# A change to a kernel

A Trainium2 kernel in raw Bass. Each change is traced through the code before it is run; then its result is given, and at the end why.

## The inputs

From the reference program:

~~~python
D_MODEL = 1024
BATCH = 1
SEQ = 128
DEPTH = 2
DEC_BATCH = 1
DEC_SEQ = 256
PAST_LEN = 128
GRID_W = 64
A_WIDTH = D_MODEL // 4
B_WIDTH = D_MODEL // 4
C_WIDTH = D_MODEL // 2
MIX_WIDTH = A_WIDTH + B_WIDTH + C_WIDTH
N_HEADS_ATTN = 8
HEAD_DIM = C_WIDTH // N_HEADS_ATTN
POOL_WINDOWS = (2, 4, 8, 16)
N_POOL_GROUPS = 4
POOL_GROUP_C = B_WIDTH // N_POOL_GROUPS
NA_ROWS_MAX = 8
NA_COLS = 16
NA_QB = NA_COLS
NA_KB = 2 * NA_COLS
PEER_HEADS = 8
PEER_KEYS = 128
PEER_EXPERTS = PEER_KEYS * PEER_KEYS
PEER_TOPK = 16
PEER_QDIM = 256
PEER_HALF = PEER_QDIM // 2
PEER_CHUNK = 128
IN_COLS = 3 * A_WIDTH + B_WIDTH + 3 * C_WIDTH
IN_SPLITS = [A_WIDTH, 2 * A_WIDTH, 3 * A_WIDTH, 3 * A_WIDTH + B_WIDTH,
             3 * A_WIDTH + B_WIDTH + C_WIDTH, 3 * A_WIDTH + B_WIDTH + 2 * C_WIDTH]
N_MOD = 6
EPS = 1e-6
NEG_INF = -1e30
kernel_name = 'hybrid_conv_pool_natten_peer_diffusion_step'
_drawn_inputs = setup_inputs
def setup_inputs(seed: int = 0) -> dict:
    key = jax.random.key(seed)
    ks = jax.random.split(key, 21)
    nrm = jax.random.normal
    f32 = jnp.float32
    D = D_MODEL
    return {
        'x_prompt': nrm(ks[0], (BATCH, SEQ, D), f32),
        'x_sample': nrm(ks[1], (DEC_BATCH, DEC_SEQ, D), f32),
        'c': nrm(ks[2], (DEC_BATCH, D), f32),
        'cache_k': nrm(ks[3], (DEC_BATCH, DEPTH, N_HEADS_ATTN, PAST_LEN, HEAD_DIM), f32),
        'cache_v': nrm(ks[4], (DEC_BATCH, DEPTH, N_HEADS_ATTN, PAST_LEN, HEAD_DIM), f32),
        'c_ctx': nrm(ks[5], (D,), f32),
        'norm1_g': 1.0 + 0.1 * nrm(ks[6], (DEPTH, D), f32),
        'norm2_g': 1.0 + 0.1 * nrm(ks[7], (DEPTH, D), f32),
        'w_ada': nrm(ks[8], (DEPTH, D, N_MOD * D), f32) * (0.5 * D ** -0.5),
        'b_ada': 0.02 * nrm(ks[9], (DEPTH, N_MOD * D), f32),
        'w_in': nrm(ks[10], (DEPTH, D, IN_COLS), f32) * D ** -0.5,
        'conv_w': nrm(ks[11], (DEPTH, 3, A_WIDTH), f32) * 3 ** -0.5,
        'pool_w': nrm(ks[12], (DEPTH, N_POOL_GROUPS, POOL_GROUP_C, POOL_GROUP_C), f32) * POOL_GROUP_C ** -0.5,
        'pool_scale': 1.0 + 0.1 * nrm(ks[13], (DEPTH, B_WIDTH), f32),
        'rpb': 0.1 * nrm(ks[14], (DEPTH, N_HEADS_ATTN, 2 * NA_ROWS_MAX - 1, 2 * NA_COLS - 1), f32),
        'w_out': nrm(ks[15], (DEPTH, MIX_WIDTH, D), f32) * MIX_WIDTH ** -0.5,
        'peer_wq': nrm(ks[16], (DEPTH, D, PEER_HEADS * PEER_QDIM), f32) * D ** -0.5,
        'peer_subkeys': nrm(ks[17], (DEPTH, PEER_HEADS, 2, PEER_KEYS, PEER_HALF), f32) * PEER_HALF ** -0.5,
        'peer_u': nrm(ks[18], (DEPTH, PEER_EXPERTS, D), f32) * D ** -0.5,
        'peer_v': nrm(ks[19], (DEPTH, PEER_EXPERTS, D), f32) * 0.5,
        'final_g': 1.0 + 0.1 * nrm(ks[20], (D,), f32),
    }
def setup_inputs(seed=0):
    import zlib
    import numpy as np
    out = dict(_drawn_inputs(seed))
    spreads = {}
    factors = {'rpb': 7.575}
    for name, (base, spread) in spreads.items():
        noise = np.random.default_rng([zlib.crc32(name.encode()), seed]).standard_normal(out[name].shape)
        drawn = base * np.exp(spread * noise) if base else spread * noise
        out[name] = __import__('jax').numpy.asarray(drawn.astype(out[name].dtype))
    for name, factor in factors.items():
        out[name] = (out[name] * factor).astype(out[name].dtype)
    return out
~~~

## The kernel

This version passes the check below. Parts that the changes do not touch are left out, as marked.

~~~python
from contextlib import ExitStack
import numpy as np
import concourse.bass as bass
from concourse import mybir
F32 = mybir.dt.float32
F32R = mybir.dt.float32r
U32 = mybir.dt.uint32
BF16 = mybir.dt.bfloat16
ALU = mybir.AluOpType
ACT = mybir.ActivationFunctionType
AX = mybir.AxisListType
P = 128
D = 1024
KC = D // P
DEPTH = 2
TCTX, TLAT = 128, 256
T = TCTX + TLAT
TB = T // P
# ... lines 19 to 23 left out
NH, HD = 8, 64
SCALE = HD ** -0.5
GRID = 64
ROWS = TLAT // GRID
NCOLS = 16
DR, DC = 15, 31
TPW = 2 * GRID - 1
KEYS = TLAT + 128
PAD = 8
PW = T + 4 * PAD
SEG_AT = (PAD, TCTX + 3 * PAD)
PH, TOPK, NK = 8, 16, 128
HP = 2 * PH
NB = NK
G = 4
NG = NB // G
NEG = -3.0e38
ROW_ADA, ROW_G1, ROW_G2, ROW_PS, ROW_CONV, ROW_FG, NROWS = 0, 48, 56, 64, 66, 72, 80
# ... lines 42 to 50 stand in the diff
WR = 4
U_PER = NB // 2
# ... lines 53 to 58 stand in the diff
ALONE = NB - 8
ROUTE_STEPS = 15
BASE = 16512
class Signal:
    def __init__(self, nc, ctx, name, per, credit=0):
        self.sem = ctx.enter_context(nc.semaphore(name))
        self.per, self.credit = per, credit
    def at(self, l, k):
        return l * self.per + (self.credit + k)
class Chain:
    def __init__(self, eng, sig, base, per):
        self.eng, self.sem, self.base, self.per, self.n = eng, sig.sem, base, per, 0
    def then(self, ins, passed=None):
        self.n += 1
        ins.then_inc(self.sem, 1)
        self.eng.wait_ge(self.sem, self.base + self.n)
        if passed is not None:
            self.eng.sem_inc(passed.sem, 1)
    def close(self):
        assert self.n == self.per, (self.n, self.per)
def build(nc, x_prompt, x_sample, c, cache_k, cache_v, c_ctx, norm1_g, norm2_g, w_ada, b_ada, w_in, conv_w,
# ... lines 80 to 83 left out
    def at(name, shape, dtype=F32, offset=None):
        size = (2 if dtype == BF16 else 4) * int(np.prod(shape[1:]))
        if offset is None:
            offset = place[0]
            place[0] += -(-size // 32) * 32
        assert offset + size <= nc.sbuf_usable_end, (name, offset + size)
        return nc.alloc_sbuf_tensor_at(name, list(shape), dtype, offset=offset)
    cst = at("cst", [P, C_FLIP])
    x = at("x", [P, KC, T])
    h = at("h", [P, KC, T])
# ... lines 94 to 104 stand in the diff
    branch = at("branch", [P, 6, T])
    pool_in = at("pool_in", [P, 2, PW])
    pool_s = at("pool_s", [P, 2, PW])
# ... lines 108 to 111 left out
    kT = at("kT", [P, 4, T])
    vN = at("vN", [P, TB, CW])
    y = at("y", [P, KC, T])
    k_out = at("k_out", [P, CW])
    cK = at("cK", [P, CW])
    cV = at("cV", [P, CW])
    cKT = at("cKT", [P, 4, P])
# ... lines 119 to 125 stand in the diff
    place[0] = arena
    h_hi = at("h_hi", [P, KC, T], F32R)
    h_lo = at("h_lo", [P, KC, T], F32R)
    u_hi = at("u_hi", [P, 2, KC, P], F32R)
    u_lo = at("u_lo", [P, 2, KC, P], F32R)
# ... lines 131 to 162 left out
    ps = ctx.enter_context(nc.psum_tensor([P, 8, 512], F32))
    tab_dram = nc.dram_tensor("bias_scratch", (NH * DR, TPW), F32)
    gate_dram = nc.dram_tensor("gate_scratch", (NK, P, T), F32).ap()
    act_dram = nc.dram_tensor("act_scratch", (NB, P, T), F32).ap()
    ident = cst[:, C_ID:C_ID + P]
    flip = mix_cst[:, 0:P]
# ... lines 169 to 173 left out
    def S(name, per, credit=0):
        return Signal(nc, ctx, name, per, credit)
# ... lines 176 to 178 left out
    xi_evac = S("xi_evac", 0)
    c_tr = S("c_tr", 0)
    silu_rdy = S("silu_rdy", 0)
    zero_rdy = S("zero_rdy", 0)
    vec_ld = S("vec_ld", 16 * 6)
    vec_tr = S("vec_tr", 1, credit=1)
    vec_rdy = S("vec_rdy", 1)
    w_ld = [S(f"w_ld{i}", 16 * FILLS) for i in range(WR)]
# ... lines 187 to 201 stand in the diff
    kc_evac = S("kc_evac", 1)
    kv_st = S("kv_st", 32)
    cache_ld = S("cache_ld", 32)
# ... lines 205 to 215 left out
    pool_mm = S("pool_mm", 1)
    branch_rdy = S("branch_rdy", 1)
    NU = 3 * NH
# ... lines 219 to 230 stand in the diff
    pq_evac = S("pq_evac", HP, credit=2)
    sk_mm = S("sk_mm", 4)
    sk_evac = S("sk_evac", 4)
# ... lines 234 to 264 left out
    vhi_rdy = S("vhi_rdy", NV)
    vlo_rdy = S("vlo_rdy", NV, credit=4 * G)
    v_mm = S("v_mm", NV, credit=4)
# ... lines 268 to 274 stand in the diff
    dve_passed = S("dve_passed", 0)
    pool_passed = S("pool_passed", 0)
    pe_passed = S("pe_passed", 0)
    sp_passed = S("sp_passed", 0)
# ... lines 279 to 287 stand in the diff
                unit_step(i, n, False)
        for n in range(4 * G):
            unit_step(NG // 2 - 1, n, True)
    @block.sync
    def _(sp):
        sp.sem_inc(g_st.sem, g_st.credit)
        sp.dma_start(cst[:], consts[:, 0:C_FLIP]).then_inc(const_ld.sem, 16)
        for tb, src in ((0, x_prompt[0]), (1, x_sample[0, 0:P]), (2, x_sample[0, P:2 * P])):
            sp.dma_start(x_nat[:, tb], src).then_inc(x_ld.sem, 16)
        sp.dma_start(c_nat[0:KC], c_ctx.rearrange("(k p) -> k p", p=P)).then_inc(const_ld.sem, 16)
        sp.dma_start(c_nat[KC:16], c[0].rearrange("(k p) -> k p", p=P)).then_inc(const_ld.sem, 16)
        with sp.Fori(0, DEPTH) as l:
            sp.wait_ge(vec_tr.sem, vec_tr.at(l, 0))
            for row, n, src in ((ROW_ADA, 48, b_ada), (ROW_G1, 8, norm1_g), (ROW_G2, 8, norm2_g),
                                (ROW_PS, 2, pool_scale)):
                sp.dma_start(vec_nat[row:row + n], src[l].rearrange("(k p) -> k p", p=P)) \
                  .then_inc(vec_ld.sem, 16)
            sp.dma_start(vec_nat[ROW_CONV:ROW_CONV + 6], conv_w[l].rearrange("w (k p) -> (w k) p", p=P)) \
              .then_inc(vec_ld.sem, 16)
# ... lines 307 to 314 stand in the diff
                        dst = wring[:, n % WR]
                if n >= W_SK0:
                    tile = peer_subkeys[l].rearrange("h q k d -> k (h q) d")[:, (n - W_SK0) * 8:
                                                                             (n - W_SK0 + 1) * 8]
                    dst = wring[:, n % WR].rearrange("p k n -> p (k n)")[:, 0:8 * P] \
                        .rearrange("p (s d) -> p s d", s=8)
                if n < WR:
                    sp.wait_ge(vlo_rdy.sem, vlo_rdy.at(l, G * (n + 1 - WR)))
                else:
                    sp.wait_ge(w_used.sem, w_used.at(l, n + 1 - WR))
                sp.dma_start(dst, tile).then_inc(w_ld[n % WR].sem, 16)
            def load_u(n, slot):
                sp.dma_start(wring[:, slot].rearrange("p k n -> p (k n)").rearrange("p (b d) -> p b d", b=2),
                             peer_u[l, bass.ds(n * (2 * P), 2 * P)].rearrange("(b p) d -> p b d", b=2)) \
                  .then_inc(w_ld[slot].sem, 16)
            def store_gates(tb, piece):
                keys = slice(piece * (NK // PIECES), (piece + 1) * (NK // PIECES))
                sp.dma_start(gate_dram[keys, :, bass.ds(tb * P, P)].rearrange("a b t -> b a t"), g_all[:, keys]) \
                  .then_inc(g_st.sem, 16)
            for n in range(WR):
                sp.wait_ge(w_used.sem, w_used.at(l, W_PER + n + 1 - WR))
                load_u(n, n)
            def more_u(i, gates_of=None, piece=0):
                for s in range(WR):
                    sp.wait_ge(ut_mm.sem, ut_mm.at(l, 0) + (i * (4 * WR) + 4 * (s + 1 - WR)))
# ... lines 340 to 355 left out
            def load_v(g, half, slot):
                sp.dma_start(wring[:, slot].rearrange("p k n -> p (k n)").rearrange("p (b d) -> p b d", b=G),
                             peer_v[l, bass.ds(g * (G * P), G * P), half * 512:(half + 1) * 512]
                             .rearrange("(b p) d -> p b d", b=G)).then_inc(w_ld[slot].sem, 16)
            sp.wait_ge(g_st.sem, g_st.at(l, 16 * PIECES * TB))
            sp.wait_ge(act_st.sem, act_st.at(l, 16 * 2 * G))
            sp.sem_inc(sp_passed.sem, 1)
            load_ga(0, 0)
            load_ga(1, 1)
            for n in range(WR):
                sp.wait_ge(ut_mm.sem, ut_mm.at(l, 2 * NB + 4 * (n + 1 - WR)))
                load_v(n // 2, n % 2, n)
            sp.wait_ge(act_st.sem, act_st.at(l, 16 * NB))
            sp.sem_inc(sp_passed.sem, 1)
            def group_loads(g, n, ga=True):
# ... lines 371 to 373 left out
                for half in range(2):
                    slot = 2 * n + half
                    sp.wait_ge(vlo_rdy.sem, l * NV + (g * (2 * G) + (G * (half - 3) + vlo_rdy.credit)))
# ... lines 377 to 380 left out
        for tb, dst in ((0, y_prompt[0]), (1, y_sample[0, 0:P]), (2, y_sample[0, P:2 * P])):
            sp.wait_ge(fo_evac.sem, 2 * (tb + 1))
            sp.dma_start(dst, y_nat[:, tb]).then_inc(y_st.sem, 16)
        sp.wait_ge(y_st.sem, 16 * TB)
# ... lines 385 to 393 stand in the diff
            pool.wait_ge(xi_evac.sem, 2 * TB)
# ... lines 395 to 400 stand in the diff
            pool.dma_start(bias_tab[0:NH * DR, GRID - NCOLS:GRID - NCOLS + DC],
                           rpb[l].rearrange("h r c -> (h r) c")).then_inc(tab_ld.sem, 16)
            for g in range(4):
                half = slice((g % 2) * 64, (g % 2) * 64 + 64)
                pool.dma_start(pool_blk[half, g // 2, half], pool_w[l, g]).then_inc(poolw_ld.sem, 16)
# ... lines 406 to 410 left out
            pool.sem_inc(pool_passed.sem, 1)
            pool.dma_start(tab_dram.ap(), bias_tab[0:NH * DR, :]).then_inc(tab_st.sem, 16)
            pool.wait_ge(tab_st.sem, tab_st.at(l, 16))
            pool.sem_inc(pool_passed.sem, 1)
            for r in range(ROWS):
                for hd in range(NH):
                    src = bass.AP(tab_dram, (hd * DR + 7 - r) * TPW, [[1, GRID], [TPW, ROWS], [1, GRID]])
                    dst = bias[(r % 2) * GRID:(r % 2 + 1) * GRID, r // 2, hd].rearrange(
                        "p (a b) -> p a b", a=ROWS)
                    pool.dma_start(dst, src).then_inc(bias_ld.sem, 16)
            pool.wait_ge(bias_ld.sem, bias_ld.at(l, 16 * ROWS * NH))
            pool.sem_inc(pool_passed.sem, 1)
            pool.wait_ge(mix_ld.sem, mix_ld.at(l, 16))
            pool.sem_inc(pool_passed.sem, 1)
            nc.gpsimd.tensor_tensor(bias_v, bias_v, colmask.unsqueeze(1).to_broadcast([P, 2 * NH * ROWS, GRID]),
                                    ALU.add).then_inc(bias_rdy.sem, 1)
            pool.wait_ge(pj_evac.sem, pj_evac.at(l, 22))
            pool.sem_inc(pool_passed.sem, 1)
# ... lines 429 to 431 left out
            pool.sem_inc(pool_passed.sem, 1)
# ... lines 433 to 435 left out
            pool.sem_inc(pool_passed.sem, 1)
            def store_acts(first, last):
                with pool.Fori(first // 2, last // 2) as i:
                    for b in range(2):
                        pool.wait_ge(gelu_rdy.sem, l * NB + (i * 2 + (b + 1 + gelu_rdy.credit)))
                        pool.sem_inc(pool_passed.sem, 1)
                        pool.dma_start(act_dram[i * 2 + b], act_h[:, b]).then_inc(act_st.sem, 16)
                        pool.wait_ge(act_st.sem, (l * NB + (i * 2 + (b + 1))) * 16)
                        pool.sem_inc(act_free.sem, 1)
            store_acts(0, ALONE)
            pool.wait_ge(g_st.sem, g_st.at(l, 16 * PIECES * TB))
            pool.sem_inc(pool_passed.sem, 1)
            nc.gpsimd.memset(acc[:], 0.0).then_inc(acc_zero.sem, 1)
            store_acts(ALONE, NB)
    @block.tensor
# ... lines 451 to 461 stand in the diff
        for n in range(2 * TB):
            tb, half = divmod(n, 2)
            for k in range(4):
                src = x_nat[:, tb, (half * 4 + k) * P:(half * 4 + k + 1) * P]
                last = nc.tensor.transpose(ps[:, n, k * P:(k + 1) * P], src, ident)
            last.then_inc(xi_mm.sem, 1)
        with pe.Fori(0, DEPTH) as l:
            pe.wait_ge(vec_ld.sem, vec_ld.at(l, 16 * 6))
# ... lines 470 to 501 stand in the diff
                    m = 16 + (n - W_IN0 - 8) * TB + tb
                    pe.wait_ge(pj_evac.sem, pj_evac.at(l, m - 1))
                    for k in range(KC):
                        last = nc.tensor.matmul(ps[:, m % 2, 0:WCOLS], h[:, k, tb * P:(tb + 1) * P], w[:, k],
                                                start=(k == 0), stop=(k == KC - 1))
                    last.then_inc(pj_mm.sem, 1)
                pe.wait_ge(pj_mm.sem, pj_mm.at(l, m + 1))
                pe.sem_inc(w_used.sem, 1)
            pe.wait_ge(pj_evac.sem, pj_evac.at(l, 16))
# ... lines 511 to 515 left out
            pe.wait_ge(mods_rdy.sem, mods_rdy.at(l, 1))
# ... lines 517 to 520 left out
            pe.wait_ge(vec_rdy.sem, vec_rdy.at(l, 1))
# ... lines 522 to 525 left out
            pe.wait_ge(pj_evac.sem, pj_evac.at(l, 22))
            pe.wait_ge(ck_evac.sem, ck_evac.at(l, 1))
            pe.wait_ge(kc_evac.sem, kc_evac.at(l, 1))
            pe.wait_ge(branch_rdy.sem, branch_rdy.at(l, 1))
            def scores(n):
# ... lines 531 to 557 stand in the diff
                    head, b, blocks, _ = unit(m)
# ... lines 559 to 574 stand in the diff
                for k in range(4):
                    at_ = ((n % 2) * 4 + k) * P
                    last = nc.tensor.transpose(ps[:, (2, 3, 4, 7)[n], k * P:(k + 1) * P], w[:, at_:at_ + P], ident)
                last.then_inc(sk_mm.sem, 1)
                if n % 2:
                    pe.wait_ge(sk_mm.sem, sk_mm.at(l, n + 1))
                    pe.sem_inc(w_used.sem, 1)
# ... lines 582 to 590 left out
            pe.wait_ge(pq_evac.sem, pq_evac.at(l, HP))
# ... lines 592 to 594 left out
            def hidden_step(jb, s, transpose=True):
                J = l * NB + (jb * 8 + s)
                if transpose:
                    slot, b = ((s + 1) // 2) % WR, (s + 1) % 2
                    if b == 0:
                        pe.wait_ge(w_ld[slot].sem, (l * FILLS + (jb + (W_PER // WR + (s + 1) // 8 + 1))) * 16)
                    rows = wring[:, slot].rearrange("p k n -> p (k n)")
                    for hh in range(2):
                        pe.wait_ge(ulo_rdy.sem, 2 * J + (hh + 3))
                        for k in range(4):
                            at_ = b * D + (4 * hh + k) * P
# ... lines 606 to 642 left out
            def unit_step(i, n, last_units):
                M = l * NV + (i * (4 * G) + n)
                group, half, b = n // (2 * G), (n // G) % 2, n % G
                bank = 3 * half
                pe.wait_ge(vlo_rdy.sem, M + (1 + vlo_rdy.credit))
# ... lines 648 to 650 left out
                if b == 0:
                    pe.wait_ge(ac_evac.sem, l * (2 * NG) + (i * 4 + (2 * group + half + 1)))
                for tb in range(TB):
                    cols = slice(tb * P, (tb + 1) * P)
# ... lines 655 to 660 left out
            pe.sem_inc(pe_passed.sem, 1)
            output_units(pe, unit_step)
            for k in range(KC):
                pe.wait_ge(ac_evac.sem, ac_evac.at(l, 2 * NG))
                pe.wait_ge(xa_evac.sem, xa_evac.at(l, k - 1))
                for tb in range(TB):
# ... lines 667 to 674 stand in the diff
            for k in range(4):
                last = nc.tensor.transpose(ps[:, bank, k * P:(k + 1) * P], h[:, half * 4 + k, tb * P:(tb + 1) * P],
                                           ident)
            last.then_inc(fo_mm.sem, 1)
    @block.scalar
# ... lines 680 to 715 stand in the diff
                src = ps[:, m % 2, 0:T]
                if m < 6:
                    last = nc.scalar.copy(branch[:, m], src)
# ... lines 719 to 731 left out
                last.then_inc(pj_evac.sem, 1)
            act.wait_ge(kc_mm.sem, kc_mm.at(l, 1))
            nc.scalar.copy(k_out[:], ps[:, 5]).then_inc(kc_evac.sem, 1)
            act.wait_ge(ck_mm.sem, ck_mm.at(l, 1))
            nc.scalar.copy(cKT[:].rearrange("p k m -> p (k m)"), ps[:, 6]).then_inc(ck_evac.sem, 1)
            for n in range(NU + 2):
# ... lines 738 to 746 stand in the diff
                    act.wait_ge(t_mm.sem, t_mm.at(l, m + 1))
                    if m >= 2:
                        act.wait_ge(o_mm.sem, o_mm.at(l, m - 1))
                    nc.scalar.copy(prT[:, m % 2].rearrange("p k q -> p (k q)")[:, 0:cols],
                                   ps[:, 2 + m % 2, 0:cols]).then_inc(t_evac.sem, 1)
                if n >= 2:
                    m = n - 2
# ... lines 754 to 765 stand in the diff
                nc.scalar.copy(pq[:, m], ps[:, m % 2, 0:T]).then_inc(pq_evac.sem, 1)
            for n in range(4):
                act.wait_ge(sk_mm.sem, sk_mm.at(l, n + 1))
                nc.scalar.copy(skT[:, 4 * n:4 * n + 4].rearrange("p s k -> p (s k)"), ps[:, (2, 3, 4, 7)[n]]) \
# ... lines 770 to 776 left out
            def hidden_step(jb, s, transpose=True, gelu=True):
                J = l * NB + (jb * 8 + s)
                if gelu:
                    p = (s - 1) % 2
                    act.wait_ge(h_mm.sem, J + h_mm.credit)
# ... lines 782 to 784 left out
                if transpose:
                    for hh in range(2):
                        act.wait_ge(ut_mm.sem, 2 * J + (hh + 3))
                        act.wait_ge(h_mm.sem, J + h_mm.credit)
# ... lines 789 to 820 left out
            def v_hi_step(i, n, lap=0):
# ... lines 822 to 824 left out
                act.wait_ge(w_ld[tile].sem, (l * FILLS + (i + ((W_PER + U_PER) // WR + 1 + lap))) * 16)
# ... lines 826 to 828 left out
            def w_hi_step(B, at_, p):
                act.wait_ge(w32_rdy.sem, l * NB + (B + 1))
                nc.scalar.copy(w_hi[:, at_], w32[:, p]).then_inc(whi_rdy.sem, 1)
# ... lines 832 to 838 left out
            def unit_step(i, n, last_units):
                if not (last_units and n >= 4 * G - 2):
                    v_hi_step(i, n + 2, (n + 2) // (4 * G))
                if n % 2 == 0 and not (last_units and n >= 2 * G):
# ... lines 843 to 849 stand in the diff
            bank = (0, 1, 2, 3, 4, 6)[n]
            act.wait_ge(fo_mm.sem, n + 1)
            nc.scalar.copy(y_nat[:, tb, half * 512:(half + 1) * 512], ps[:, bank]).then_inc(fo_evac.sem, 1)
    @block.vector
    def _(dve):
        for sig in (xo_evac, ulo_rdy, vlo_rdy, ac_evac, xa_evac):
            dve.sem_inc(sig.sem, sig.credit)
        V = nc.vector
        def norm(N):
            ch = Chain(dve, norm_ch, N * 5, 5)
            var, std, r = norm_t[:, 0], norm_t[:, 1], norm_t[:, 2]
            dve.wait_ge(sum_mm.sem, N + 1)
            V.tensor_scalar(var, ps[:, 5, 0:T], 1.0 / D, EPS, ALU.mult, ALU.add).then_inc(var_rdy.sem, 1)
            dve.wait_ge(std_rdy.sem, N + 1)
            ch.then(V.reciprocal(r, std))
            ch.then(V.tensor_tensor(std, r, r, ALU.mult))
            ch.then(V.tensor_tensor(std, std, var, ALU.mult))
# ... lines 867 to 873 stand in the diff
                                              mods[:, gate_row + k, v:v + 1], x[:, k, seg_cols(v)],
                                              ALU.mult, ALU.add)
            last.then_inc(evac.sem, 1)
        dve.wait_ge(const_ld.sem, 48)
# ... lines 878 to 894 stand in the diff
            def tap(w, b):
                return vecs[:, ROW_CONV + 2 * w + b:ROW_CONV + 2 * w + b + 1]
            for b in range(2):
                last = V.tensor_scalar(y[:, b], conv_u[:, b], tap(1, b), None, ALU.mult)
            ch.then(last)
# ... lines 900 to 909 left out
            dve.wait_ge(pj_evac.sem, pj_evac.at(l, 8))
# ... lines 911 to 918 left out
            for v, (lo, hi) in enumerate(SEGS):
                cols = slice(SEG_AT[v], SEG_AT[v] + hi - lo)
# ... lines 921 to 923 left out
            for v, (lo, hi) in enumerate(SEGS):
                cols = slice(SEG_AT[v], SEG_AT[v] + hi - lo)
# ... lines 926 to 928 left out
            for b, bank in enumerate((4, 7)):
                last = V.tensor_scalar(y[:, 2 + b], ps[:, bank, 0:T], vecs[:, ROW_PS + b:ROW_PS + b + 1], None,
                                       ALU.mult)
            last.then_inc(branch_rdy.sem, 1)
            ch = Chain(dve, att_ch, att_ch.at(l, 0), 2 * NU)
            for n in range(NU + 1):
                if n < NU:
# ... lines 936 to 950 stand in the diff
                dve.wait_ge(xo_mm.sem, xo_mm.at(l, k + 1))
                add_gated(GT1, k % 2, k, xo_evac)
# ... lines 953 to 955 left out
            def hidden_step(jb, s):
                J = l * NB + (jb * 8 + s)
                for hh in range(2):
                    dve.wait_ge(uhi_rdy.sem, 2 * J + (hh + 3))
                    part_ = slice(4 * hh, 4 * hh + 4)
# ... lines 961 to 964 left out
            with dve.Fori(0, TB) as tb:
# ... lines 966 to 970 left out
                dve.sem_inc(dve_passed.sem, 1)
# ... lines 972 to 1103 left out
            def add_sums(i, e):
                half = e % 2
                dve.wait_ge(v_mm.sem, l * NV + (i * (4 * G) + (G * (e + 1) + v_mm.credit)))
                dve.wait_ge(ac_evac.sem, l * (2 * NG) + (i * 4 + (e + 1)))
                for tb in range(TB):
                    cols = slice(half * 512, (half + 1) * 512)
# ... lines 1110 to 1134 left out
def constants():
# ... lines 1136 to 1145 left out
    for b in range(2):
        for half in range(2):
            w = 2 ** (2 * b + half + 1)
            for lo, hi in SEGS:
                t, n = np.arange(hi - lo), hi - lo
                count = np.clip(t + w - 1 - w // 2, 0, n - 1) - np.clip(t - w // 2, 0, n - 1) + 1
# ... lines 1152 to 1173 left out
~~~

## The check

Each version is built for the chip and then run in the instruction-level simulator with its race detector on. The run must end, and the outputs must be finite and agree with the reference within bounds. A version can fail by a data race, a semaphore race, a deadlock, NaN or inf, wrong values, a read of memory that it has not written, or a refusal by the build. The simulator fills memory that was never written with NaN and refuses most reads of bytes that still belong to an earlier tile.

## Change 1, to the kernel above

~~~diff
--- before.py
+++ after.py
@@ -42,9 +42,10 @@
 SH1, SC1, GT1, SH2, SC2, GT2 = (KC * i for i in range(6))
 C_ID, C_ONE, C_IOTA, C_FLIP, C_MASK, C_RCNT = 0, 128, 256, 384, 512, 576
 NCONST = C_RCNT + 2 * T
-N_ADA, N_IN, N_OUT, N_WQ = 24, 10, 4, 8
-W_IN0 = N_ADA
-W_OUT0 = W_IN0 + N_IN
+N_ADA1, N_ADA2, N_IN, N_OUT, N_WQ = 8, 16, 10, 4, 8
+W_IN0 = N_ADA1
+W_ADA2 = W_IN0 + N_IN
+W_OUT0 = W_ADA2 + N_ADA2
 W_WQ0 = W_OUT0 + N_OUT
 W_SK0 = W_WQ0 + N_WQ
 W_PER = W_SK0 + 2
@@ -53,6 +54,7 @@
 V_PER = 2 * NG
 assert W_PER % WR == 0 and U_PER % WR == 0 and V_PER % WR == 0
 FILLS = (W_PER + U_PER + V_PER) // WR
+ADA_TURN = 18
 TOPK_STEPS, GATE_STEPS = 16, 16
 EXP_STEP = 11
 PIECES = 8
@@ -94,11 +96,10 @@
     wring = at("wring", [P, WR, KC, WCOLS])
     vec_nat = at("vec_nat", [P, P])
     vecs = at("vecs", [P, NROWS])
-    silu_c = at("silu_c", [P, KC, 2])
+    silu_c = at("silu_c", [P, KC, 32])
     mods = at("mods", [P, 6 * KC, 2])
     gs = at("gs", [P, 2, KC, 2])
-    pool_blk = at("pool_blk", [P, 2, P])
-    stat = at("stat", [P, 2, 4])
+    stat = at("stat", [P, 3, 4])
     iota4 = at("iota4", [P, P, 4], BF16)
     arena = place[0]
     x_nat = at("x_nat", [P, TB, D], offset=arena)
@@ -119,7 +120,9 @@
     bias_tab = at("bias_tab", [P, TPW])
     bias = at("bias", [P, 2, NH, TLAT])
     norm_t = at("norm_t", [P, 3, T])
-    pr = at("pr", [P, 2, KEYS])
+    pool_blk = at("pool_blk", [P, 2, P])
+    mod_raw = at("mod_raw", [P, 8 * P])
+    pr = at("pr", [P, 3, KEYS])
     prT = at("prT", [P, 2, 3, P])
     c_nat = at("c_nat", [16, P])
     mix_cst = at("mix_cst", [P, NCONST - C_FLIP])
@@ -187,15 +190,17 @@
     mix_ld = S("mix_ld", 16)
     iota_rdy = S("iota_rdy", 0)
     w_used = S("w_used", W_PER)
-    sq_rdy = S("sq_rdy", 2)
+    sq_rdy = S("sq_rdy", 2 * KC)
     sum_mm = S("sum_mm", 2)
     var_rdy = S("var_rdy", 2)
     std_rdy = S("std_rdy", 2)
-    xn_rdy = S("xn_rdy", 2)
-    h_rdy = S("h_rdy", 2)
+    xn_rdy = S("xn_rdy", 2 * 4)
+    h_rdy = S("h_rdy", 2 * 4)
     norm_ch = S("norm_ch", 2 * 5)
-    mods_rdy = S("mods_rdy", 1)
-    mods_ch = S("mods_ch", 1)
+    ada_evac = S("ada_evac", 2)
+    ada_tr = S("ada_tr", 2)
+    mods_rdy = S("mods_rdy", 2)
+    mods_ch = S("mods_ch", 2)
     pj_mm = S("pj_mm", 22)
     pj_evac = S("pj_evac", 22, credit=2)
     kc_mm = S("kc_mm", 1)
@@ -219,12 +224,12 @@
     s_mm = S("s_mm", NU)
     att_ch = S("att_ch", 2 * NU)
     nmax_rdy = S("nmax_rdy", NU)
-    exp_rdy = S("exp_rdy", NU, credit=2)
+    exp_rdy = S("exp_rdy", NU, credit=3)
     pr_rdy = S("pr_rdy", NU)
     t_mm = S("t_mm", NU)
     t_evac = S("t_evac", NU, credit=2)
     o_mm = S("o_mm", NU)
-    o_evac = S("o_evac", NU, credit=2)
+    o_evac = S("o_evac", NU, credit=1)
     xo_mm = S("xo_mm", KC)
     xo_evac = S("xo_evac", KC, credit=2)
     pq_mm = S("pq_mm", HP)
@@ -268,7 +273,7 @@
     ac_evac = S("ac_evac", 2 * NG, credit=2)
     acc_zero = S("acc_zero", 1)
     xa_mm = S("xa_mm", KC)
-    xa_evac = S("xa_evac", KC, credit=2)
+    xa_evac = S("xa_evac", KC, credit=KC)
     fo_mm = S("fo_mm", 0)
     fo_evac = S("fo_evac", 0)
     y_st = S("y_st", 0)
@@ -279,9 +284,13 @@
     block = ctx.enter_context(nc.Block())
     def seg_cols(v):
         return slice(SEGS[v][0], SEGS[v][1])
+    def ada_tile(slot):
+        return wring[:, slot].rearrange("p k n -> p (k n)").rearrange("p (k n) -> p k n", k=KC // 2)
     def unit(n):
         head, b = divmod(n, 3)
         return head, b, (3 if b else 1), slice(b * P, (b + 1) * P)
+    def s_bank(n):
+        return (0, 1, 6)[n % 3]
     def output_units(eng, unit_step):
         with eng.Fori(0, NG // 2 - 1) as i:
             for n in range(4 * G):
@@ -307,8 +316,13 @@
             sp.dma_start(vec_nat[ROW_FG:ROW_FG + 8], final_g.rearrange("(k p) -> k p", p=P)) \
               .then_inc(vec_ld.sem, 16)
             for n in range(W_PER):
-                for first, count, src in ((0, N_ADA, w_ada), (W_IN0, N_IN, w_in), (W_OUT0, N_OUT, w_out),
-                                          (W_WQ0, N_WQ, peer_wq)):
+                for first, count, ada in ((0, N_ADA1, 0), (W_ADA2, N_ADA2, N_ADA1)):
+                    if first <= n < first + count:
+                        cols, half = divmod(n - first + ada, 2)
+                        tile = w_ada[l, half * (D // 2):(half + 1) * (D // 2)].rearrange(
+                            "(k p) n -> p k n", p=P)[:, :, cols * 512:(cols + 1) * 512]
+                        dst = ada_tile(n % WR)
+                for first, count, src in ((W_IN0, N_IN, w_in), (W_OUT0, N_OUT, w_out), (W_WQ0, N_WQ, peer_wq)):
                     if first <= n < first + count:
                         tile = src[l].rearrange("(k p) n -> p k n", p=P)[:, :, (n - first) * WCOLS:
                                                                          (n - first + 1) * WCOLS]
@@ -385,9 +399,7 @@
     @block.gpsimd
     def _(pool):
         pool.sem_inc(act_free.sem, act_free.credit)
-        nc.gpsimd.memset(pool_blk[:], 0.0).then_inc(zero_rdy.sem, 1)
-        pool.wait_ge(zero_rdy.sem, 1)
-        pool.sem_inc(pool_passed.sem, 1)
+        nc.gpsimd.memset(silu_c[:], 0.0).then_inc(zero_rdy.sem, 1)
         with pool.Fori(0, DEPTH) as l:
             pool.wait_ge(xa_evac.sem, xa_evac.at(l, 0))
             pool.sem_inc(pool_passed.sem, 1)
@@ -395,6 +407,7 @@
             pool.sem_inc(pool_passed.sem, 1)
             pool.dma_start(mix_cst[:], consts[:, C_FLIP:]).then_inc(mix_ld.sem, 16)
             nc.gpsimd.memset(bias_tab[:], 0.0)
+            nc.gpsimd.memset(pool_blk[:], 0.0)
             nc.gpsimd.memset(pool_in[:], 0.0).then_inc(pad_rdy.sem, 1)
             pool.wait_ge(pad_rdy.sem, pad_rdy.at(l, 1))
             pool.sem_inc(pool_passed.sem, 1)
@@ -451,11 +464,12 @@
     def _(pe):
         for sig in (vec_tr, gq_mm, h_mm, v_mm):
             pe.sem_inc(sig.sem, sig.credit)
-        def sums(N):
-            pe.wait_ge(sq_rdy.sem, N + 1)
-            for k in range(KC):
+        def sums(N, blocks):
+            for k in blocks:
+                pe.wait_ge(sq_rdy.sem, N * KC + (k + 1))
                 last = nc.tensor.matmul(ps[:, 5, 0:T], ones, h[:, k], start=(k == 0), stop=(k == KC - 1))
-            last.then_inc(sum_mm.sem, 1)
+                if k == KC - 1:
+                    last.then_inc(sum_mm.sem, 1)
         pe.wait_ge(const_ld.sem, 48)
         pe.wait_ge(x_ld.sem, 16 * TB)
         nc.tensor.transpose(ps[:, 7, 0:16], c_nat[:], ident[0:16, 0:16]).then_inc(c_tr.sem, 1)
@@ -470,32 +484,49 @@
             pe.wait_ge(silu_rdy.sem, 1)
             nc.tensor.transpose(ps[:, 7, 0:NROWS], vec_nat[0:NROWS], ident[0:NROWS, 0:NROWS]) \
                 .then_inc(vec_tr.sem, 1)
-            sums(2 * l)
+            sums(2 * l, range(KC))
             def tile_in(n):
                 pe.wait_ge(w_ld[n % WR].sem, w_ld[n % WR].at(l, 16 * (n // WR + 1)))
                 return wring[:, n % WR]
-            for n in range(N_ADA):
-                w = tile_in(n)
-                for b in range(2):
-                    blk = 2 * n + b
-                    for k in range(KC):
-                        last = nc.tensor.matmul(ps[:, 6, 2 * blk:2 * blk + 2], w[:, k, b * P:(b + 1) * P],
-                                                silu_c[:, k], start=(k == 0), stop=(k == KC - 1))
+            def modulation(n, t, banks):
+                tile_in(n)
+                w = ada_tile(n % WR)
+                cols, half = divmod(t, 2)
+                out = slice((cols % 4) * P, (cols % 4 + 1) * P)
+                for k in range(KC // 2):
+                    for j in range(4):
+                        last = nc.tensor.matmul(ps[32 * j:32 * j + 32, banks[cols // 4], out],
+                                                silu_c[:, half * (KC // 2) + k], w[:, k, j * P:(j + 1) * P],
+                                                start=(half == 0 and k == 0),
+                                                stop=(half == 1 and k == KC // 2 - 1))
                 last.then_inc(w_used.sem, 1)
-            def column_blocks(tiles, first, mm, evac, src):
+            def modulation_turned(part_, banks):
+                pe.wait_ge(ada_evac.sem, ada_evac.at(l, part_ + 1))
+                for i, bank in enumerate(banks):
+                    for k in range(4):
+                        at_ = (4 * i + k) * P
+                        last = nc.tensor.transpose(ps[:, bank, k * P:(k + 1) * P], mod_raw[:, at_:at_ + P], ident)
+                last.then_inc(ada_tr.sem, 1)
+            for n in range(N_ADA1):
+                modulation(n, n, (6,))
+            modulation_turned(0, (6,))
+            def column_blocks(tiles, first, mm, evac, src, h_part=None, after=None):
                 for n in tiles:
                     w = tile_in(n)
                     for b in range(2):
                         m = 2 * (n - first) + b
                         pe.wait_ge(evac.sem, evac.at(l, m - 1))
                         for k in range(KC):
+                            if h_part is not None and m == 0 and k % 2 == 0:
+                                pe.wait_ge(h_rdy.sem, h_rdy.at(l, 4 * h_part + k // 2 + 1))
                             last = nc.tensor.matmul(ps[:, m % 2, 0:T], w[:, k, b * P:(b + 1) * P], src[:, k],
                                                     start=(k == 0), stop=(k == KC - 1))
                         last.then_inc(mm.sem, 1)
+                        if after is not None:
+                            after(m)
                     pe.wait_ge(mm.sem, mm.at(l, m + 1))
                     pe.sem_inc(w_used.sem, 1)
-            pe.wait_ge(h_rdy.sem, h_rdy.at(l, 1))
-            column_blocks(range(W_IN0, W_IN0 + 8), W_IN0, pj_mm, pj_evac, h)
+            column_blocks(range(W_IN0, W_IN0 + 8), W_IN0, pj_mm, pj_evac, h, h_part=0)
             for n in (W_IN0 + 8, W_IN0 + 9):
                 w = tile_in(n)
                 for tb in range(TB):
@@ -531,27 +562,33 @@
                 head, b, _, q_cols = unit(n)
                 rows = slice((head % 2) * HD, (head % 2 + 1) * HD)
                 q = qT[rows, head // 2, q_cols]
-                pe.wait_ge(exp_rdy.sem, exp_rdy.at(l, n - 1))
+                pe.wait_ge(exp_rdy.sem, exp_rdy.at(l, n - 2))
+                bank = s_bank(n)
                 if b == 0:
-                    nc.tensor.matmul(ps[:, n % 2, 0:P], q, kT[rows, head // 2, 0:TCTX], start=True, stop=True) \
+                    nc.tensor.matmul(ps[:, bank, 0:P], q, kT[rows, head // 2, 0:TCTX], start=True, stop=True) \
                         .then_inc(s_mm.sem, 1)
                 else:
-                    nc.tensor.matmul(ps[:, n % 2, 0:TLAT], flip, bias[:, b - 1, head], start=True, stop=False)
-                    nc.tensor.matmul(ps[:, n % 2, 0:TLAT], q, kT[rows, head // 2, TCTX:T], start=False, stop=True)
-                    nc.tensor.matmul(ps[:, n % 2, TLAT:KEYS], q, cKT[rows, head // 2], start=True, stop=True) \
+                    nc.tensor.matmul(ps[:, bank, 0:TLAT], flip, bias[:, b - 1, head], start=True, stop=False)
+                    nc.tensor.matmul(ps[:, bank, 0:TLAT], q, kT[rows, head // 2, TCTX:T], start=False, stop=True)
+                    nc.tensor.matmul(ps[:, bank, TLAT:KEYS], q, cKT[rows, head // 2], start=True, stop=True) \
                         .then_inc(s_mm.sem, 1)
             pe.wait_ge(bias_rdy.sem, bias_rdy.at(l, 1))
             scores(0)
+            scores(1)
             for n in range(NU + 1):
-                if n + 1 < NU:
-                    scores(n + 1)
+                if n + 2 < NU:
+                    scores(n + 2)
+                if n < N_ADA2:
+                    modulation(W_ADA2 + n, n, (4, 7))
+                if n == ADA_TURN:
+                    modulation_turned(1, (4, 7))
                 if n < NU:
                     head, b, blocks, _ = unit(n)
                     pe.wait_ge(pr_rdy.sem, pr_rdy.at(l, n + 1))
                     pe.wait_ge(t_evac.sem, t_evac.at(l, n - 1))
                     for k in range(blocks):
                         last = nc.tensor.transpose(ps[:, 2 + n % 2, k * P:(k + 1) * P],
-                                                   pr[:, n % 2, k * P:(k + 1) * P], ident)
+                                                   pr[:, n % 3, k * P:(k + 1) * P], ident)
                     last.then_inc(t_mm.sem, 1)
                 if n >= 1:
                     m = n - 1
@@ -559,16 +596,16 @@
                     pair = slice((head // 2) * P, (head // 2 + 1) * P)
                     values = [vN[:, 0, pair]] if b == 0 else [vN[:, 1, pair], vN[:, 2, pair], cV[:, pair]]
                     pe.wait_ge(t_evac.sem, t_evac.at(l, m + 1))
-                    pe.wait_ge(o_evac.sem, o_evac.at(l, m - 1))
+                    pe.wait_ge(o_evac.sem, o_evac.at(l, m))
                     for k in range(blocks):
-                        last = nc.tensor.matmul(ps[:, 5 + m % 2, 0:P], values[k], prT[:, m % 2, k],
+                        last = nc.tensor.matmul(ps[:, 5, 0:P], values[k], prT[:, m % 2, k],
                                                 start=(k == 0), stop=(k == blocks - 1))
                     last.then_inc(o_mm.sem, 1)
             pe.wait_ge(o_evac.sem, o_evac.at(l, NU))
-            column_blocks(range(W_OUT0, W_OUT0 + N_OUT), W_OUT0, xo_mm, xo_evac, y)
-            sums(2 * l + 1)
-            pe.wait_ge(h_rdy.sem, h_rdy.at(l, 2))
-            column_blocks(range(W_WQ0, W_WQ0 + N_WQ), W_WQ0, pq_mm, pq_evac, h)
+            column_blocks(range(W_OUT0, W_OUT0 + N_OUT), W_OUT0, xo_mm, xo_evac, y,
+                          after=lambda m: sums(2 * l + 1, [m - 2] if m >= 2 else []))
+            sums(2 * l + 1, (KC - 2, KC - 1))
+            column_blocks(range(W_WQ0, W_WQ0 + N_WQ), W_WQ0, pq_mm, pq_evac, h, h_part=1)
             for n in range(4):
                 tile = W_SK0 + n // 2
                 w = tile_in(tile)[:].rearrange("p k n -> p (k n)")
@@ -667,8 +704,8 @@
                     last = nc.tensor.transpose(ps[:, k % 2, tb * P:(tb + 1) * P], acc[:, tb, k * P:(k + 1) * P],
                                                ident)
                 last.then_inc(xa_mm.sem, 1)
-        sums(2 * DEPTH)
-        pe.wait_ge(h_rdy.sem, 2 * DEPTH + 1)
+        sums(2 * DEPTH, range(KC))
+        pe.wait_ge(h_rdy.sem, 4 * (2 * DEPTH + 1))
         for n in range(2 * TB):
             tb, half = divmod(n, 2)
             bank = (0, 1, 2, 3, 4, 6)[n]
@@ -680,36 +717,44 @@
     def _(act):
         for sig in (pj_evac, exp_rdy, t_evac, o_evac, pq_evac, s_next, gq_evac, gelu_rdy):
             act.sem_inc(sig.sem, sig.credit)
+        def squares(x_in, l, rise):
+            for k in range(KC):
+                act.wait_ge(x_in.sem, x_in.at(l, rise + k + 1))
+                nc.scalar.activation(h[:, k], x[:, k], ACT.Square).then_inc(sq_rdy.sem, 1)
         def norm(N, l, which):
-            nc.scalar.activation(h[:], x[:], ACT.Square).then_inc(sq_rdy.sem, 1)
             act.wait_ge(var_rdy.sem, N + 1)
             nc.scalar.activation(norm_t[:, 1], norm_t[:, 0], ACT.Sqrt).then_inc(std_rdy.sem, 1)
-            act.wait_ge(xn_rdy.sem, N + 1)
-            if which is None:
-                for k in range(KC):
+            if which is not None:
+                act.wait_ge(mods_rdy.sem, mods_rdy.at(l, which + 1))
+            for k in range(KC):
+                if k % 2 == 0:
+                    act.wait_ge(xn_rdy.sem, N * 4 + (k // 2 + 1))
+                if which is None:
                     last = nc.scalar.activation(h[:, k], h[:, k], ACT.Copy, scale=vecs[:, ROW_FG + k:ROW_FG + k + 1])
-            else:
-                act.wait_ge(mods_rdy.sem, mods_rdy.at(l, 1))
-                shift = (SH1, SH2)[which]
-                for k in range(KC):
+                else:
+                    shift = (SH1, SH2)[which]
                     for v in range(2):
                         last = nc.scalar.activation(h[:, k, seg_cols(v)], h[:, k, seg_cols(v)], ACT.Identity,
                                                     scale=gs[:, which, k, v:v + 1],
                                                     bias=mods[:, shift + k, v:v + 1])
-            last.then_inc(h_rdy.sem, 1)
+                if k % 2:
+                    last.then_inc(h_rdy.sem, 1)
         for n in range(2 * TB):
             tb, half = divmod(n, 2)
             act.wait_ge(xi_mm.sem, n + 1)
             nc.scalar.copy(x[:, half * 4:half * 4 + 4, tb * P:(tb + 1) * P],
                            ps[:, n].rearrange("p (k t) -> p k t", t=P)).then_inc(xi_evac.sem, 1)
         act.wait_ge(c_tr.sem, 1)
-        nc.scalar.activation(silu_c[:], ps[:, 7, 0:16].rearrange("p (v k) -> p k v", v=2), ACT.Silu) \
+        act.wait_ge(zero_rdy.sem, 1)
+        nc.scalar.activation(silu_c[:, :, 0:2], ps[:, 7, 0:16].rearrange("p (v k) -> p k v", v=2), ACT.Silu) \
             .then_inc(silu_rdy.sem, 1)
         with act.Fori(0, DEPTH) as l:
+            act.wait_ge(xi_evac.sem, 2 * TB)
+            squares(xa_evac, l, -KC)
             act.wait_ge(vec_tr.sem, vec_tr.at(l, 1))
             nc.scalar.copy(vecs[:], ps[:, 7, 0:NROWS]).then_inc(vec_rdy.sem, 1)
-            act.wait_ge(xi_evac.sem, 2 * TB)
-            act.wait_ge(xa_evac.sem, xa_evac.at(l, 0))
+            act.wait_ge(w_used.sem, w_used.at(l, N_ADA1))
+            nc.scalar.copy(mod_raw[:, 0:4 * P], ps[:, 6]).then_inc(ada_evac.sem, 1)
             norm(2 * l, l, 0)
             for m in range(22):
                 act.wait_ge(pj_mm.sem, pj_mm.at(l, m + 1))
@@ -738,9 +783,14 @@
                 if n < NU:
                     keys = P if unit(n)[1] == 0 else KEYS
                     act.wait_ge(nmax_rdy.sem, nmax_rdy.at(l, n + 1))
-                    nc.scalar.activation(pr[:, n % 2, 0:keys], ps[:, n % 2, 0:keys], ACT.Exp,
-                                         bias=stat[:, n % 2, 1:2], accum_out=stat[:, n % 2, 2:3]) \
+                    nc.scalar.activation(pr[:, n % 3, 0:keys], ps[:, s_bank(n), 0:keys], ACT.Exp,
+                                         bias=stat[:, n % 3, 1:2], accum_out=stat[:, n % 3, 2:3]) \
                         .then_inc(exp_rdy.sem, 1)
+                if n == ADA_TURN:
+                    act.wait_ge(w_used.sem, w_used.at(l, W_ADA2 + N_ADA2))
+                    for i, bank in enumerate((4, 7)):
+                        last = nc.scalar.copy(mod_raw[:, i * 4 * P:(i + 1) * 4 * P], ps[:, bank])
+                    last.then_inc(ada_evac.sem, 1)
                 if 1 <= n <= NU:
                     m = n - 1
                     cols = unit(m)[2] * P
@@ -754,12 +804,12 @@
                     head, _, _, q_cols = unit(m)
                     rows = slice((head % 2) * HD, (head % 2 + 1) * HD)
                     act.wait_ge(o_mm.sem, o_mm.at(l, m + 1))
-                    nc.scalar.copy(y[rows, 4 + head // 2, q_cols], ps[rows, 5 + m % 2, 0:P]) \
+                    nc.scalar.copy(y[rows, 4 + head // 2, q_cols], ps[rows, 5, 0:P]) \
                         .then_inc(o_evac.sem, 1)
-            act.wait_ge(xo_evac.sem, xo_evac.at(l, KC))
+            squares(xo_evac, l, 0)
             norm(2 * l + 1, l, 1)
             act.wait_ge(kv_st.sem, kv_st.at(l, 32))
-            act.wait_ge(h_rdy.sem, h_rdy.at(l, 2))
+            act.wait_ge(h_rdy.sem, h_rdy.at(l, 8))
             nc.scalar.copy(h_hi[:], h[:]).then_inc(hh_rdy.sem, 1)
             for m in range(HP):
                 act.wait_ge(pq_mm.sem, pq_mm.at(l, m + 1))
@@ -843,7 +893,7 @@
                     b = n // 2 + G
                     w_hi_step(i * (2 * G) + b, b % (2 * G), b % 2)
             output_units(act, unit_step)
-        act.wait_ge(xa_evac.sem, xa_evac.at(DEPTH, 0))
+        squares(xa_evac, DEPTH, -KC)
         norm(2 * DEPTH, None, None)
         for n in range(2 * TB):
             tb, half = divmod(n, 2)
@@ -867,7 +917,9 @@
             ch.then(V.tensor_scalar(std, std, -0.5, 1.5, ALU.mult, ALU.add))
             ch.then(V.tensor_tensor(r, r, std, ALU.mult))
             ch.close()
-            V.tensor_tensor(h[:], x[:], r.unsqueeze(1).to_broadcast([P, KC, T]), ALU.mult).then_inc(xn_rdy.sem, 1)
+            for k in range(0, KC, 2):
+                V.tensor_tensor(h[:, k:k + 2], x[:, k:k + 2], r.unsqueeze(1).to_broadcast([P, 2, T]), ALU.mult) \
+                    .then_inc(xn_rdy.sem, 1)
         def add_gated(gate_row, bank, k, evac):
             for v in range(2):
                 last = V.scalar_tensor_tensor(x[:, k, seg_cols(v)], ps[:, bank, seg_cols(v)],
@@ -878,17 +930,20 @@
         V.tensor_copy(iota4[:], iota.unsqueeze(2).to_broadcast([P, P, 4])).then_inc(iota_rdy.sem, 1)
         with dve.Fori(0, DEPTH) as l:
             norm(2 * l)
-            dve.wait_ge(w_used.sem, w_used.at(l, N_ADA))
-            dve.wait_ge(vec_rdy.sem, vec_rdy.at(l, 1))
-            ch = Chain(dve, mods_ch, mods_ch.at(l, 0), 1)
-            ch.then(V.tensor_tensor(mods[:], ps[:, 6, 0:12 * KC].rearrange("p (j v) -> p j v", v=2),
-                                    vecs[:, 0:48].unsqueeze(2).to_broadcast([P, 48, 2]), ALU.add))
-            ch.close()
-            for which, (part_, row) in enumerate(((SC1, ROW_G1), (SC2, ROW_G2))):
-                last = V.scalar_tensor_tensor(gs[:, which], mods[:, part_:part_ + KC], 1.0,
-                                              vecs[:, row:row + KC].unsqueeze(2).to_broadcast([P, KC, 2]),
-                                              ALU.add, ALU.mult)
-            last.then_inc(mods_rdy.sem, 1)
+            def modulation(which, banks, scale, gain):
+                dve.wait_ge(ada_tr.sem, ada_tr.at(l, which + 1))
+                dve.wait_ge(vec_rdy.sem, vec_rdy.at(l, 1))
+                ch = Chain(dve, mods_ch, mods_ch.at(l, which), 1)
+                for i, bank in enumerate(banks):
+                    rows = slice(16 * (which + i), 16 * (which + i + 1))
+                    last = V.tensor_tensor(mods[:, rows], ps[:, bank].rearrange("p (j v) -> p j v", v=32)[:, :, 0:2],
+                                           vecs[:, rows].unsqueeze(2).to_broadcast([P, 16, 2]), ALU.add)
+                ch.then(last)
+                ch.close()
+                V.scalar_tensor_tensor(gs[:, which], mods[:, scale:scale + KC], 1.0,
+                                       vecs[:, gain:gain + KC].unsqueeze(2).to_broadcast([P, KC, 2]),
+                                       ALU.add, ALU.mult).then_inc(mods_rdy.sem, 1)
+            modulation(0, (6,), SC1, ROW_G1)
             dve.wait_ge(pj_evac.sem, pj_evac.at(l, 6))
             ch = Chain(dve, conv_ch, conv_ch.at(l, 0), 4)
             ch.then(V.tensor_tensor(conv_u[:], branch[:, 4:6], branch[:, 0:2], ALU.mult))
@@ -936,15 +991,17 @@
                     head, b, _, _ = unit(n)
                     keys = P if b == 0 else KEYS
                     dve.wait_ge(s_mm.sem, s_mm.at(l, n + 1))
-                    ch.then(V.reduce_max(stat[:, n % 2, 0:1], ps[:, n % 2, 0:keys], AX.X))
-                    V.tensor_scalar(stat[:, n % 2, 1:2], stat[:, n % 2, 0:1], -1.0, None, ALU.mult) \
+                    ch.then(V.reduce_max(stat[:, n % 3, 0:1], ps[:, s_bank(n), 0:keys], AX.X))
+                    V.tensor_scalar(stat[:, n % 3, 1:2], stat[:, n % 3, 0:1], -1.0, None, ALU.mult) \
                         .then_inc(nmax_rdy.sem, 1)
+                if n == ADA_TURN + 2:
+                    modulation(1, (4, 7), SC2, ROW_G2)
                 if n >= 1:
                     m = n - 1
                     keys = P if unit(m)[1] == 0 else KEYS
                     dve.wait_ge(exp_rdy.sem, exp_rdy.at(l, m + 1))
-                    ch.then(V.reciprocal(stat[:, m % 2, 3:4], stat[:, m % 2, 2:3]))
-                    V.tensor_scalar(pr[:, m % 2, 0:keys], pr[:, m % 2, 0:keys], stat[:, m % 2, 3:4], None,
+                    ch.then(V.reciprocal(stat[:, m % 3, 3:4], stat[:, m % 3, 2:3]))
+                    V.tensor_scalar(pr[:, m % 3, 0:keys], pr[:, m % 3, 0:keys], stat[:, m % 3, 3:4], None,
                                     ALU.mult).then_inc(pr_rdy.sem, 1)
             ch.close()
             for k in range(KC):
~~~

### Trace

1. The hunks, in order.
- Tile numbering: ada 0–7, `w_in` 8–17, ada 18–33, `w_out` 34–37, `wq` 38–45, subkeys 46–47. `ADA_TURN = 18`.
- SBUF: `silu_c` 32 wide; `stat` and `pr` three slots; `pool_blk` moves into the arena; new `mod_raw`.
- Signals: `sq_rdy` 16 a layer; `xn_rdy`, `h_rdy` 8; `ada_evac`, `ada_tr`, `mods_rdy`, `mods_ch` 2; credits `exp_rdy` 3, `o_evac` 1, `xa_evac` 8.
- Helpers `ada_tile`, `s_bank` (0, 1, 6).
- SP: ada loads of 512 rows by 512 columns.
- Pool: `silu_c` memset, `zero_rdy` wait removed, `pool_blk` memset each layer.
- PE: blockwise `sums`; `modulation` and `modulation_turned` in banks 6, 4, 7; finer `h_rdy` waits; scores two ahead; attention output in bank 5 only.
- ACT: `squares`, split `norm`, `mod_raw` copies.
- DVE: split normalisation, two `modulation` calls.

2. Ring count. 8+10+16+4+8+2 = 48, as before, so `FILLS` and the assert hold. A slot holds 8×256 = 2048 values, which is 4×512 in `ada_tile`. `w_used` rises once a tile in tile order: 8 after the first ada part, 34 after the second, matching both ACT waits. Increments 9 and 35 are `sem_inc` calls behind a `pj_mm` or `xo_mm` wait on later matmuls. The Trainium skill, "TensorE: Matmul & The Clock Gate", states that matmuls end in program order, so those cannot overtake 8 or 34.

3. Are the values laid out correctly? Tile t=0: cols 0, half 0, rows k·128+p, against `silu_c[:, k]`. t=1: half 1, against `silu_c[:, 4+k]`. Output `[32j+v, (cols%4)·128+c]` holds column cols·512+j·128+c. After transposing block k, the element sits at `[c, k·128+32j+v]`, so `(j v)` with v=32 gives index 4k+j, the 128-column block. Part 0 fills rows 0–15 (SH1, SC1). For n=18, SP computes divmod(0+8, 2) = (4, 0), block 16, and PE's local cols 0 lands in bank 4, rows 16–31. n=33 gives global cols 11, local 7, bank 7, blocks 44–47. The mapping agrees end to end.

4. Does a `start` wipe an open group? The Trainium skill, "PSUM — Partial Sum Buffer", says a first matmul clears bits over its bank and written quadrants, and leaves data alone. Each j owns one quadrant. Group cols=0 ends at t=1 before cols=1 starts at t=2. Between halves in attention, PE writes only banks 0, 1, 6, 2, 3 and 5, never 4 or 7. All 128 partitions and 512 columns are written before ACT copies the bank.

5. Operand legality. Stationary is [128, 32], moving [128, 128], outputs start at partitions 0, 32, 64, 96. The tensor page of step 2 lists these four tile positions and lets column tiles be chosen by output partition. Its remark about an unsupported quadrant 3 concerns the `xbus_sel` table, and a 4×4 packing is measured there. Each DVE `tensor_tensor` has at most one PSUM input.

6. First writers. `silu_c`: memset, then `act.wait_ge(zero_rdy.sem, 1)`, Silu, then PE's `silu_rdy` wait, so columns 2–31 are zero. The removed Pool wait guarded the `pool_blk` DMAs; these now follow `pool.wait_ge(pad_rdy...)`, raised by the `pool_in` memset, which every core runs after its share of the `pool_blk` memset. That memset follows `xa_evac.at(l, 0)` = 8l+8 and `xi_evac`. `mod_raw` is written by ACT before each `ada_evac` and read by PE only after it.

7. Space. The fixed part changes by +960 −1024 +32 bytes; the mixing arena grows 1024+4096+1536 = 6656. The printed tensors reach about 166 KB against 224 KiB; lines 108–111 are left out. `norm_t` precedes the insertions and keeps its arena offset.

8. `squares`. The wait is 8l+k+1. At l=0 the credit of 8 meets it after `xi_evac`; at l=1, 9..16 means block k of layer 0 was added; the final call waits 17..24. `sums` block 0 writes bank 5 after PE has passed `ac_evac.at(l, 2 * NG)`. In the second norm, `after(m)` runs block m−2: m=2 needs `xo_evac` 1, which follows `xo_mm` 1, already issued. m=7 gives block 5, then 6 and 7 follow and raise `sum_mm`. `o_evac.at(l, NU)` frees bank 5 beforehand.

9. `h` handover. DVE overwrites `h` after `sum_mm`; ACT waits N·4+k//2+1; PE waits `h_rdy.at(l, 4·h_part+k//2+1)` during m=0, collecting all four. ACT's `at(l, 8)` and the final 4·5 = 20 are the full counts. Any further `h_rdy` wait in the omitted lines cannot be checked.

10. Bank 6. Modulation, ACT copy (`w_used` 8), transposes (`ada_evac` 1), DVE read (`ada_tr` 1). PE's `mods_rdy.at(l, 1)` wait stands among the omitted lines that hold the cache transposes, and `ck_evac.at(l, 1)` precedes `scores(2)`. Is there a cycle at layer start? ACT's `mod_raw` copy needs only PE's matmuls, DVE's `norm` needs ACT's Sqrt, and ACT waits `mods_rdy` after that Sqrt. The chain resolves.

11. Attention slots. `scores(n)` waits 3+n−2, meaning exps 0..n−3 finished: `scores(3)` in bank 0 needs exp 0, `scores(23)` in bank 6 needs exp 20. Exp(n) overwrites `pr[n % 3]`; one trip earlier ACT waited `t_mm.at(l, n-1)`, which covers transpose n−3. `stat[n % 3]` is rewritten after `s_mm` n+1, itself behind exp n−3. The accumulator column's earlier reader, reciprocal n−3, is chained before `nmax_rdy` n+1. Output m waits `o_evac.at(l, m)`, meaning m copies done, so bank 5 is free.

12. Banks 4 and 7. `branch_rdy.at(l, 1)` ends DVE's pooling reads before the first modulation. At trip 18 PE waits `ada_evac` 2. ACT reaches its copy after trip 17 (`t_mm` 17 and `o_mm` 16, both from PE trip 16) and exp 18 (scores 18, PE trip 16; DVE needs exp 16 first). Nothing there depends on PE trip 18. DVE at trip 20 waits `ada_tr` 2, issued at PE trip 18 without needing `pr_rdy` 19. The subkey transposes reuse these banks after `h_rdy` 5–8, which follow ACT's `mods_rdy.at(l, 2)` wait.

13. Same-engine reads on DVE. SC2 rows 32–39 come from `last`, waited by `ch.then(last)`. GT1 rows 16–23 come from the instruction before it, with that wait and many DVE instructions in between before `add_gated`. `mods_ch.at(l, which)` gives targets 2l+1 and 2l+2.

14. Weighing. No printed line yields an unordered access, a cycle, an unwritten read or a misplaced value. The riskiest new access is the transposes into banks 4 and 7 in mid-attention, closed by `pe.wait_ge(ada_evac.sem, ada_evac.at(l, part_ + 1))`. The residual risks are a refusal of the partition-96 fp32 matmul and a stale count in omitted lines. The version is expected to pass.

Verdict before the run: it passes the check (chance of passing: 74 in 100).

### Result

The version passed the check.

## Why change 1 passed

A near version failed with a data race:

~~~text
PsumBankConflict: PSUM bank conflict (core 0): PE WRITE(ps_117) and the earlier Activation READ(ps_117) both use PSUM bank 5, partitions 0-31, and nothing orders them: the earlier instruction is Activation instruction #66 and engine PE is only synchronized with Activation instructions through #65.
Prior Instruction I-6230 : ACT TensorCopy wait:S[o_mm]>=R[Activation_tmp_6213] out=[dt.float32@y_70_set+1536:[[3072, 64], [1, 128]]] in=[dt.float32@ps_117_set+2560:[[4096, 64], [1, 128]]]  update:S[o_evac]++1
[cut]
~~~

From that version to this one:

~~~diff
--- before.py
+++ after.py
@@ -230,5 +230,5 @@
     t_evac = S("t_evac", NU, credit=2)
     o_mm = S("o_mm", NU)
-    o_evac = S("o_evac", NU, credit=2)
+    o_evac = S("o_evac", NU, credit=1)
     xo_mm = S("xo_mm", KC)
     xo_evac = S("xo_evac", KC, credit=2)
@@ -292,6 +292,4 @@
     def s_bank(n):
         return (0, 1, 6)[n % 3]
-    def o_cols(n):
-        return slice((n % 2) * P, (n % 2 + 1) * P)
     def output_units(eng, unit_step):
         with eng.Fori(0, NG // 2 - 1) as i:
@@ -599,7 +597,7 @@
                     values = [vN[:, 0, pair]] if b == 0 else [vN[:, 1, pair], vN[:, 2, pair], cV[:, pair]]
                     pe.wait_ge(t_evac.sem, t_evac.at(l, m + 1))
-                    pe.wait_ge(o_evac.sem, o_evac.at(l, m - 1))
+                    pe.wait_ge(o_evac.sem, o_evac.at(l, m))
                     for k in range(blocks):
-                        last = nc.tensor.matmul(ps[:, 5, o_cols(m)], values[k], prT[:, m % 2, k],
+                        last = nc.tensor.matmul(ps[:, 5, 0:P], values[k], prT[:, m % 2, k],
                                                 start=(k == 0), stop=(k == blocks - 1))
                     last.then_inc(o_mm.sem, 1)
@@ -807,5 +805,5 @@
                     rows = slice((head % 2) * HD, (head % 2 + 1) * HD)
                     act.wait_ge(o_mm.sem, o_mm.at(l, m + 1))
-                    nc.scalar.copy(y[rows, 4 + head // 2, q_cols], ps[rows, 5, o_cols(m)]) \
+                    nc.scalar.copy(y[rows, 4 + head // 2, q_cols], ps[rows, 5, 0:P]) \
                         .then_inc(o_evac.sem, 1)
             squares(xo_evac, l, 0)
~~~

The tightest place is bank 5, now the only bank for attention outputs. PE waits `o_evac.at(l, m)` with `credit=1`, which is l·24+1+m. ACT's opening `sem_inc` supplies only 1, so copies 0..m−1 have finished before `ps[:, 5, 0:P]` is written.

The near version waited for the same number, `o_evac.at(l, m - 1)` with `credit=2`, but that covers only m−1 copies. Copy m−1 could still read bank 5 while output m was written through `o_cols(m)` into the other 128 columns. The message's prior instruction, I-6230, reads `ps_117_set+2560` (5·512, column 0) and writes `y_70_set+1536` (4·384, column 0), which is unit 0. The PE write is not printed; by the code it is output m=1, the only write to bank 5 that follows output 0 without waiting for copy 0. The last of its waits that an ACT copy must meet is `t_evac.at(l, m + 1)`, raised by the ACT copy just before copy 0, which fits #65 against #66.

The rule comes from the Trainium skill, "PSUM — Partial Sum Buffer", and the message likewise names only bank and partitions: two engines on one bank and quadrant collide even at disjoint columns, and a colliding read can return wrong data. The original kernel had the same credit 2 and `m - 1` wait. It was protected by `ps[:, 5 + m % 2, 0:P]`, which alternated banks 5 and 6. Bank 6 now holds scores through `s_bank`. Behaviour on a chip: not run.

The trace in hindsight. Step 11 decided it: "`o_evac.at(l, m)`, meaning m copies done, so bank 5 is free" recounts as 1+m against credit 1. Step 14 ranked banks 4 and 7 as the riskiest access, while the near run failed at bank 5, whose output wait got one sentence.

Steps resting on left-out lines: step 2 (width 256 for `WCOLS`), step 7 (`CW` and the omitted tensors), step 8 (that `ac_evac` frees bank 5), step 10 (the position of the cache transposes relative to the `mods_rdy` wait). The result settles both doubts of step 14 for the build and simulator: the partition-96 fp32 matmul was accepted and no stale count surfaced. On a chip: not run.

To carry over. When a double-buffered PSUM output is folded from two banks into one, subtract the semaphore's credit from the writer's wait and check that it covers the immediately preceding evacuation. Alternating columns inside one bank and quadrant does not separate PE from ACT.
